# A change to a kernel

A Trainium2 kernel in raw Bass. Each change is traced through the code before it is run; then its result is given, and at the end why.

## The inputs

From the reference program:

~~~python
D_MODEL = 2048
BATCH = 1
SEQ = 256
DEPTH = 1
DEC_BATCH = 8
DEC_SEQ = 1
PAST_LEN = 256
PAGE_SIZE = 128
N_META = 16
SB_HEADS = 16
SB_HEAD_DIM = 64
D_ATTN = SB_HEADS * SB_HEAD_DIM
SB_SCALE = SB_HEAD_DIM ** -0.5
SB_BIAS_INIT = -7.0
Q_BLOCK = 128
D_CONV = D_MODEL // 2
CONV_WIDTH = 31
PEER_HEADS = 8
PEER_N_KEYS = 128
PEER_N_EXPERTS = PEER_N_KEYS * PEER_N_KEYS
PEER_QUERY_DIM = 256
PEER_HALF = PEER_QUERY_DIM // 2
PEER_TOPK = 16
PEER_TOKEN_CHUNK = 128
IN_COLS = 3 * D_ATTN + 2 * D_CONV + 2 * D_MODEL
SPLITS = (D_ATTN, 2 * D_ATTN, 3 * D_ATTN, 3 * D_ATTN + 2 * D_CONV, 3 * D_ATTN + 2 * D_CONV + D_MODEL)
RMS_EPS = 1e-6
LN_EPS = 1e-5
kernel_name = "hybrid_stickbreak_conformer_peer_step"
_drawn_inputs = setup_inputs
def setup_inputs(seed: int = 0) -> dict:
    key = jax.random.key(seed)
    ks = jax.random.split(key, 24)
    n_pages = PAST_LEN // PAGE_SIZE
    n_used = DEC_BATCH * n_pages
    n_pool = n_used + (n_used + 3) // 4
    f32 = jnp.float32
    def nrm(k, shape, scale):
        return jax.random.normal(k, shape, f32) * scale
    page_table = jax.random.permutation(ks[0], n_pool)[:n_used].reshape(DEC_BATCH, n_pages).astype(jnp.int32)
    return {
        'x_prompt': nrm(ks[1], (BATCH, SEQ, D_MODEL), 1.0),
        'x_sample': nrm(ks[2], (DEC_BATCH, DEC_SEQ, D_MODEL), 1.0),
        'cache_k': nrm(ks[3], (DEPTH, n_pool, PAGE_SIZE, SB_HEADS, SB_HEAD_DIM), 1.0),
        'cache_v': nrm(ks[4], (DEPTH, n_pool, PAGE_SIZE, SB_HEADS, SB_HEAD_DIM), 1.0),
        'state_conv': nrm(ks[5], (DEPTH, DEC_BATCH, CONV_WIDTH - 1, D_CONV), 0.5),
        'page_table': page_table,
        'meta_tokens': nrm(ks[6], (N_META, D_MODEL), 1.0),
        'norm_mix_g': 1.0 + nrm(ks[7], (DEPTH, D_MODEL), 0.02),
        'w_in': nrm(ks[8], (DEPTH, D_MODEL, IN_COLS), D_MODEL ** -0.5),
        'sb_bias': SB_BIAS_INIT + nrm(ks[22], (DEPTH, SB_HEADS), 0.1),
        'w_dw': nrm(ks[9], (DEPTH, CONV_WIDTH, D_CONV), CONV_WIDTH ** -0.5),
        'b_dw': nrm(ks[10], (DEPTH, D_CONV), 0.02),
        'conv_ln_g': 1.0 + nrm(ks[11], (DEPTH, D_CONV), 0.02),
        'conv_ln_b': nrm(ks[12], (DEPTH, D_CONV), 0.02),
        'w_branch_attn': nrm(ks[13], (DEPTH, D_ATTN, D_MODEL), D_ATTN ** -0.5),
        'w_branch_conv': nrm(ks[14], (DEPTH, D_CONV, D_MODEL), D_CONV ** -0.5),
        'w_out': nrm(ks[15], (DEPTH, D_MODEL, D_MODEL), D_MODEL ** -0.5),
        'norm_ffn_g': 1.0 + nrm(ks[16], (DEPTH, D_MODEL), 0.02),
        'w_query': nrm(ks[17], (DEPTH, D_MODEL, PEER_HEADS * PEER_QUERY_DIM), D_MODEL ** -0.5),
        'sub_keys': nrm(ks[18], (DEPTH, 2, PEER_N_KEYS, PEER_HALF), PEER_HALF ** -0.5),
        'expert_u': nrm(ks[19], (DEPTH, PEER_N_EXPERTS, D_MODEL), D_MODEL ** -0.5),
        'expert_v': nrm(ks[20], (DEPTH, PEER_N_EXPERTS, D_MODEL), 0.5 * PEER_HEADS ** -0.5),
        'norm_final_g': 1.0 + nrm(ks[21], (D_MODEL,), 0.02),
    }
def setup_inputs(seed=0):
    import zlib
    import numpy as np
    out = dict(_drawn_inputs(seed))
    spreads = {}
    factors = {'cache_k': 3.058,
     'cache_v': 2.873,
     'sb_bias': 8.0,
     'b_dw': 3.749,
     'conv_ln_g': 4.952,
     'conv_ln_b': 5.439,
     'w_branch_attn': 2.854,
     'norm_ffn_g': 4.301,
     'norm_final_g': 2.759}
    for name, (base, spread) in spreads.items():
        noise = np.random.default_rng([zlib.crc32(name.encode()), seed]).standard_normal(out[name].shape)
        drawn = base * np.exp(spread * noise) if base else spread * noise
        out[name] = __import__('jax').numpy.asarray(drawn.astype(out[name].dtype))
    for name, factor in factors.items():
        out[name] = (out[name] * factor).astype(out[name].dtype)
    return out
~~~

## The kernel

This version passes the check below. Parts that the changes do not touch are left out, as marked.

~~~python
from contextlib import ExitStack
import concourse.bass as bass
from concourse import mybir
F32 = mybir.dt.float32
F32R = mybir.dt.float32r
U32 = mybir.dt.uint32
I32 = mybir.dt.int32
ACT = mybir.ActivationFunctionType
ALU = mybir.AluOpType
AX_X = mybir.AxisListType.X
P = 128
D = 2048
KD = D // P
SEQ, DEC, META = 256, 8, 16
LIVE = SEQ + DEC
NT = LIVE + META
HEADS, HD = 16, 64
DA = HEADS * HD
KA = DA // P
DC = 1024
KC = DC // P
# ... lines 22 to 24 left out
NK = 128
RMS_EPS, LN_EPS = 1e-6, 1e-5
HALF = 8
QT = HALF // 2
RAW, SPLIT = 4, 4
AHEAD = 3
T_IN, T_BR, T_OUT, T_QRY = 72, 16, 16, 16
PAIR_ATT = 24
PAIR_Q, PAIR_V, PAIR_GLU, PAIR_IN = 4, 12, 20, T_IN // 2
PAIR_BR = PAIR_IN + T_BR // 2
PAIR_OUT = PAIR_BR + T_OUT // 2
PAIR_QRY = PAIR_OUT + T_QRY // 2
PAIR_U = PAIR_QRY + NK // 2
# ... lines 38 to 41 left out
TG = 32
TD = LIVE - TG
# ... lines 44 to 55 left out
def program(nc, ctx, weights, xT, gains, u_tiles, expert_v, v_rows, cache_k, cache_v, stateT, page_table, sb_bias,
          w_dwT, conv_vecs, sub_keysT, yT, kvT, conv_p, conv_s):
    at = {}
# ... lines 59 to 64 left out
        at[name] = -(-(offset + size) // 32) * 32
        return t
    raw = place("raw", 0, [P, RAW, HALF, P])
    hi = [place(f"hi{s}", at["raw"] + 2048 * s, [P, QT, P], F32R) for s in range(SPLIT)]
    lo = [place(f"lo{s}", at["hi3"] + 2048 * s, [P, QT, P], F32R) for s in range(SPLIT)]
# ... lines 70 to 74 left out
    eps = place("eps", at["bias"], [P, 2])
# ... lines 76 to 94 left out
    X = 38400
    assert early <= X
    gates = place("gates", X, [P, 2 * KD, LIVE])
    h2 = [place("h2_hi", X, [P, KD, LIVE], F32R), place("h2_lo", X + 16896, [P, KD, LIVE], F32R)]
# ... lines 99 to 101 left out
    attn = place("attn", at["yc"], [P, KA, LIVE])
# ... lines 103 to 125 left out
    GH = 4
# ... lines 127 to 152 left out
    QK = at["attn"]
    at_p = [place("at_hi", QK, [P, KA, LIVE], F32R), place("at_lo", QK + 8448, [P, KA, LIVE], F32R)]
# ... lines 155 to 158 left out
    work2 = place("work2", W2, [P, 4, LIVE])
    acc2 = place("acc2", at["work2"], [P, LIVE])
    rstd2 = place("rstd2", at["acc2"], [P, LIVE])
    root2 = place("root2", at["rstd2"], [P, LIVE])
# ... lines 163 to 203 left out
    whl = [place(f"whl{s}", at["scratch"] + 1856 * s, [P, 2, TD], F32R) for s in range(2)]
# ... lines 205 to 212 left out
    ps = ctx.enter_context(nc.psum_tensor("ps", [P, 8, 512], F32))
# ... lines 214 to 220 left out
    raw_in = [[sem(f"raw_in{s}_{r}") for r in range(2)] for s in range(RAW)]
    hi_done, lo_done, mm_done = sem("hi_done"), sem("lo_done"), sem("mm_done")
    tile_free = [sem("tile_free0"), sem("tile_free1")]
    vec_step = sem("vec_step")
    act_step = sem("act_step")
    steps = {"vec": 0, "act": 0}
    def vchain(ins):
        steps["vec"] += 1
        ins.then_inc(vec_step, 1)
    def vwait(dve):
        dve.wait_ge(vec_step, steps["vec"])
    a_halves = weights
    def load_half(sp, c, s, src):
        for r in range(2):
            sp.wait_ge(hi_done, 2 * c + r + 1)
            sp.wait_ge(lo_done, 2 * c + r + 1)
            sp.dma_start(raw[:, s, QT * r:QT * r + QT].rearrange("p a b -> p (a b)"),
                         src[:, QT * P * r:QT * P * (r + 1)]).then_inc(raw_in[s][r], 16)
    def raw_quarter(k):
        return raw[:, k // 2 % RAW, QT * (k % 2):QT * (k % 2) + QT]
    def split_hi(act, q0, k):
        act.wait_ge(raw_in[k // 2 % RAW][k % 2], 2 * q0 + 16 * (k // (2 * RAW)) + 16)
        act.wait_ge(mm_done, q0 + k + 1)
        nc.scalar.copy(hi[k % SPLIT][:], raw_quarter(k)).then_inc(hi_done, 1)
    def split_lo(dve, q0, k):
        dve.wait_ge(hi_done, q0 + k + 2 * RAW + 1)
        dve.wait_ge(mm_done, q0 + k + 1)
        nc.vector.tensor_tensor(lo[k % SPLIT][:], raw_quarter(k), hi[k % SPLIT][:].bitcast(F32),
                                ALU.subtract).then_inc(lo_done, 1)
    def tile_done(eng, i, b):
        eng.wait_ge(mm_done, 8 * i + 4 * b + 4 + SPLIT)
    def quarter_products(pe, q0, k, out, rhs, first, n, start, stop):
        pe.wait_ge(hi_done, q0 + k + 2 * RAW + 1)
        for j in range(QT):
            a = hi[k % SPLIT][:, j]
            pe.matmul(out, a, rhs[0][:, first + j, 0:n], start=start and j == 0, stop=False)
            pe.matmul(out, a, rhs[1][:, first + j, 0:n], start=False, stop=False)
        pe.wait_ge(lo_done, q0 + k + 2 * RAW + 1)
        for j in range(QT):
            m = pe.matmul(out, lo[k % SPLIT][:, j], rhs[0][:, first + j, 0:n], start=False,
                          stop=stop and j == QT - 1)
        m.then_inc(mm_done, 1)
    def pe_tile(pe, i, b, rhs, n, bank=None):
        for r in range(4):
            quarter_products(pe, 8 * i, 4 * b + r, ps[:, b if bank is None else bank, 0:n], rhs, QT * r, n,
                             r == 0, r == 3)
    def pe_pairs(pe, first, last, rhs, n):
        with pe.Fori(first, last) as i:
            for b in range(2):
                pe.wait_ge(tile_free[b], i + 1)
# ... lines 271 to 281 left out
    sq_ready, sq_used, sum_ready, root_ready = sem("sq_ready"), sem("sq_used"), sem("sum_ready"), sem("root_ready")
    norm_ready, norm_hi, norm_lo = sem("norm_ready"), sem("norm_hi"), sem("norm_lo")
    CALL = (None, 0, KC, KC + KD)
    CALL_N = KD
# ... lines 286 to 291 left out
    def pe_sum(pe, total, call, tiles, n):
        pe.wait_ge(sq_used, call + tiles)
        pe.matmul(ps[:, 7, 0:n], ones[:], total[:, 0:n], start=True, stop=True).then_inc(sum_ready, 1)
    def act_root(act, rt, nth, dim, e, n, at_bank=7):
        act.wait_ge(sum_ready, nth)
# ... lines 297 to 313 stand in the diff
                                       scalar=gain[:, g, j:j + 1] if isinstance(j, int) else gain[:, g, bass.ds(j, 1)],
                                       in1=rs[:, 0:n], op0=ALU.mult, op1=ALU.mult).then_inc(norm_ready, 1)
    def norm_hi_part(act, parts, slots, s, j, count, n):
        act.wait_ge(norm_ready, count + 1)
        nc.scalar.copy(parts[0][:, j, 0:n], slots[:, s, 0:n]).then_inc(norm_hi, 1)
    def norm_lo_part(dve, parts, slots, s, j, count, n):
        dve.wait_ge(norm_hi, count + 1)
        nc.vector.tensor_tensor(parts[1][:, j, 0:n], slots[:, s, 0:n], parts[0][:, j, 0:n].bitcast(F32),
                                ALU.subtract).then_inc(norm_lo, 1)
    def pe_tile_follow(pe, i, b, rhs, n, ready, count):
        for r in range(4):
            pe.wait_ge(ready, count + QT * (r + 1))
            quarter_products(pe, 8 * i, 4 * b + r, ps[:, b, 0:n], rhs, QT * r, n, r == 0, r == 3)
# ... lines 327 to 340 left out
    bd_made, bd_ready, at_hi, at_lo = sem("bd_made"), sem("bd_ready"), sem("at_hi"), sem("at_lo")
# ... lines 342 to 346 left out
    t_added, a_ready, o_ready, o_done = sem("t_added"), sem("a_ready"), sem("o_ready"), sem("o_done")
    act_go, pe_go, dve_go = sem("act_go"), sem("pe_go"), sem("dve_go")
    NG = HEADS // GH
# ... lines 350 to 353 left out
        return NORM_AT.index(step) if step in NORM_AT else None
    GATE_TILES = 2 * (PAIR_IN - PAIR_GLU)
# ... lines 356 to 366 left out
        both = [fresh.pop(0)]
# ... lines 368 to 370 left out
    tap_order.append([(KC - 1, 0)])
    tap_at = {t: n for n, t in enumerate(t for part in tap_order for t in part)}
    rest = []
    for j in range(KC):
        left = [k for k in range(1, TAPS) if (j, k) not in tap_at]
        rest += [((m + 0.5) / len(left), j, k) for m, k in enumerate(left)]
    rest = [(j, k) for _, j, k in sorted(rest)]
# ... lines 378 to 383 stand in the diff
        return t[:, 256 * slot(i):256 * slot(i) + 256]
    def last_of(t, i):
        return t[:, 1024 + P * slot(i):1024 + P * slot(i) + P]
    def main_bank(i):
        return ps[:, 2 + i % 2, 256 * (i // 2):256 * (i // 2) + 256]
# ... lines 389 to 404 stand in the diff
            def stream(first, last):
                with sp.Fori(first, last) as i:
                    for s in range(RAW):
                        load_half(sp, 4 * i + s, s, a_halves[4 * i + s])
            stream(1, PAIR_V + 2)
            for b in range(2):
                sp.wait_ge(tile_free[b], PAIR_V + 1)
            sp.dma_start(kvT.rearrange("(j p) t -> p j t", p=P), qkv[:, KA:3 * KA, :]).then_inc(kv_done, 16)
# ... lines 413 to 422 stand in the diff
            pool.sem_inc(tile_free[0], 1)
            pool.sem_inc(tile_free[1], 1)
            nc.gpsimd.memset(ones[:], 1.0).then_inc(fill0, 1)
            nc.gpsimd.memset(eps[:, 0:1], RMS_EPS).then_inc(fill0, 1)
            nc.gpsimd.memset(eps[:, 1:2], LN_EPS).then_inc(fill0, 1)
# ... lines 428 to 432 left out
            for j in range(KC):
                nc.gpsimd.memset(cv[:, j, 0:PADC], 0.0).then_inc(const_ready, 1)
            pool.wait_ge(const_ready, 5 + KC)
# ... lines 436 to 448 left out
            pool.wait_ge(tile_free[0], PAIR_Q + 1)
            pool.wait_ge(tile_free[1], PAIR_Q + 1)
# ... lines 451 to 459 left out
            pool.wait_ge(const_ready, 10 + KC)
# ... lines 461 to 486 left out
            pool.wait_ge(tile_free[0], PAIR_V + 1)
            pool.wait_ge(tile_free[1], PAIR_V + 1)
# ... lines 489 to 506 left out
        def _(act):
            act.sem_inc(hi_done, 2 * RAW)
# ... lines 509 to 520 left out
            def copy_out(b):
                def f(i):
                    nc.scalar.copy(qkv[:, 2 * i + b, :], ps[:, b, 0:NT]).then_inc(tile_free[b], 1)
                return f
            def glu_gate(i):
                act.wait_ge(glu_done, i - PAIR_V + 1)
                nc.scalar.activation(sg[:], ps[:, 0, 0:NT], ACT.Sigmoid).then_inc(tile_free[0], 1)
            def gate_out(i, b):
                nc.scalar.copy(gates[:, 2 * (i - PAIR_GLU) + b, :], ps[:, b, 0:LIVE]).then_inc(tile_free[b], 1)
            def hi_one(t, r):
                split_hi(act, 8 * (PAIR_GLU + t // 2), 4 * (t % 2) + AHEAD + r)
            def out(t):
                tile_done(act, PAIR_GLU + t // 2, t % 2)
                gate_out(PAIR_GLU + t // 2, t % 2)
            def gate_tile(t):
                for r in range(4):
                    hi_one(t, r)
                out(t)
# ... lines 539 to 598 left out
            for g in range(NG):
# ... lines 600 to 620 left out
                nc.scalar.copy(sp_hi[:], e[:]).then_inc(sp_parts, 1)
# ... lines 622 to 624 left out
                gate_tile(t + 4)
                hi_one(t + 5, 0)
                exp_t(g)
                for r in (1, 2, 3):
                    hi_one(t + 5, r)
                out(t + 5)
                if g == NG - 1:
                    act.wait_ge(z_ready, 2 * NG)
                    act.wait_ge(last_ready, 2 * NG)
                    act.wait_ge(zm_ready, NG)
                    act.wait_ge(o_done, 3)
# ... lines 636 to 642 stand in the diff
            pe.sem_inc(mm_done, SPLIT)
            pe.wait_ge(fill0, 3)
            for _ in range(5):
                pe.matmul(ps[:, 6, :].rearrange("p (a b) -> p a b", a=4), ones[:], spread(ones[:], 1, 4),
                          start=True, stop=True)
            pe_tile_follow(pe, 0, 0, h2, LIVE, raw_h_lo, 0)
            pe_tile(pe, 0, 1, h2, LIVE)
            for r in range(4):
                quarter_products(pe, 8, r, ps[:, 2, 0:LIVE], h2, QT * r, LIVE, r == 0, r == 3)
                if r == LATER - 1:
                    pe.wait_ge(x_sum, 3)
                    for j in range(QT):
                        m = pe.matmul(ps[:, 7, 0:NT], ones[:], sqs[:, j, :], start=j == 0, stop=j == QT - 1)
# ... lines 656 to 664 stand in the diff
                m = pe.transpose(ps[0:DEC, 2 + j // 4, P * (j % 4):P * (j % 4) + P], qkv[:, j, SEQ:LIVE], ident[:])
            m.then_inc(q_tr, 1)
            pe_tile(pe, PAIR_Q, 1, h, NT)
            pe_pairs(pe, PAIR_Q + 1, PAIR_V, h, NT)
            def gate_tile(t):
                pe.wait_ge(tile_free[t % 2], PAIR_GLU + t // 2 + 1)
                pe_tile(pe, PAIR_GLU + t // 2, t % 2, h, LIVE)
            def head(g, i):
                r, j = HD * (i % 2), 2 * g + i // 2
                return qkv[r:r + HD, j], qkv[r:r + HD, KA + j]
            def values(g):
                pe.wait_ge(o_done, g + 1)
# ... lines 677 to 761 left out
            for i in range(PAIR_V, PAIR_GLU):
                for b in range(2):
                    pe.wait_ge(tile_free[b], i + 1)
# ... lines 765 to 789 left out
        def _(dve):
# ... lines 791 to 802 left out
            def q_out(t):
                tile_done(dve, t // 2, t % 2)
                bank = t if t < 4 else t % 2
# ... lines 806 to 908 left out
            for i in range(PAIR_K, PAIR_GLU):
                b = i - PAIR_K
                for k in range(8):
# ... lines 912 to 916 left out
                    if i == PAIR_SOFT and k == 0:
# ... lines 918 to 920 left out
                        vwait(dve)
# ... lines 922 to 926 left out
                    if i == PAIR_SOFT + 1 and k == 4:
# ... lines 928 to 934 left out
                        vwait(dve)
# ... lines 936 to 957 left out
            def state_conv(js):
                for j in js:
                    old = st[:, DEC * PADC * j:DEC * PADC * (j + 1)].rearrange("p (b t) -> p b t", t=PADC)
                    vchain(nc.vector.tensor_tensor(stp[:], old, spread(dw[:, j, 0:PADC], 1, DEC), ALU.mult))
                    vwait(dve)
                    vchain(nc.vector.tensor_reduce(yc[:, j, SEQ:LIVE], stp[:], AX_X, ALU.add))
                    vwait(dve)
            def state_newest():
# ... lines 966 to 970 left out
                vwait(dve)
# ... lines 972 to 990 left out
            def softplus_lo(g):
                dve.wait_ge(sp_parts, 2 * g + 1)
                nc.vector.tensor_tensor(sp_lo[:], e[:], sp_hi[:].bitcast(F32), ALU.subtract).then_inc(sp_parts, 1)
# ... lines 994 to 1000 left out
            def keep_outputs(g):
                dve.wait_ge(o_ready, g + 1)
                nc.vector.tensor_copy(attn[:, 2 * g:2 * g + 2, 0:SEQ],
                                      ps[:, 6, :].rearrange("p (j t) -> p j t", j=2)).then_inc(o_done, 1)
# ... lines 1005 to 1008 left out
            for t in range(GATE_TILES):
# ... lines 1010 to 1020 left out
                elif t - 1 in Z_AFTER or t - 1 in O_AFTER:
# ... lines 1022 to 1024 left out
                    if t - 1 in O_AFTER:
                        keep_outputs(O_AFTER.index(t - 1))
                    if t - 1 in Z_AFTER:
                        g = Z_AFTER.index(t - 1)
# ... lines 1029 to 1032 left out
                        one_tap(o)
                    lo_one(t, 2)
                    for o in taps[4:len(taps) // 2 + 2]:
                        one_tap(o)
# ... lines 1037 to 1042 stand in the diff
                        lo_one(t, r)
                        for o in taps[2 * r:2 * r + 2]:
                            one_tap(o)
                        if r == 2:
                            softplus(g)
                elif t - 4 in Z_AFTER:
                    g = Z_AFTER.index(t - 4)
                    for r in range(4):
                        lo_one(t, r)
                        for o in taps[2 * r:2 * r + 2]:
                            one_tap(o)
                        if r == 2:
# ... lines 1055 to 1063 stand in the diff
                    nc.vector.tensor_tensor(at_p[1][:, 0:KA // 2], attn[:, 0:KA // 2],
                                            at_p[0][:, 0:KA // 2].bitcast(F32), ALU.subtract).then_inc(at_lo, 1)
    cv_hi, cv_lo = sem("cv_hi"), sem("cv_lo")
    sig_done, x_back = sem("sig_done"), sem("x_back")
# ... lines 1068 to 1076 left out
    def mid_sync(sp):
        sp.dma_start(x[:], xT).then_inc(x_back, 16)
        def stream(first, last):
            with sp.Fori(first, last) as i:
                for s in range(RAW):
                    load_half(sp, 4 * i + s, s, a_halves[4 * i + s])
        stream(PAIR_IN + 1, PAIR_BR + 1)
        sp.wait_ge(at_lo, 2)
        sp.dma_start(skT, sub_keysT).then_inc(sk_in, 16)
        stream(PAIR_BR + 1, PAIR_OUT + 1)
        sp.wait_ge(x2_done, KD)
# ... lines 1088 to 1092 left out
    def mid_gpsimd(pool):
# ... lines 1094 to 1099 left out
        for j in range(1, KC):
            pool_sum(pool, acc2, work2, j, CALL[1], LIVE)
        pool.wait_ge(sum_ready, 2)
        nc.gpsimd.memset(acc2[:], 0.0).then_inc(acc_zero, 1)
        pool.wait_ge(acc_zero, 1)
        with pool.Fori(0, KD // 2) as i:
            for b in range(2):
                pool.wait_ge(sq_ready, CALL[2] + 2 * i + b + 1)
                pool.wait_ge(sq_used, CALL[2] + 2 * i + b)
# ... lines 1109 to 1116 stand in the diff
        sigmoid(0)
        for m in range(32):
            split_hi(act, 8 * (PAIR_IN + m // 8), m % 8 + AHEAD)
            if m in (0, 1):
                sigmoid(1 + m)
            if 4 <= m < 8:
                for j in (2 * (m - 4), 2 * (m - 4) + 1):
# ... lines 1124 to 1126 left out
                    nc.scalar.square(work2[:, j % 4, :], yc[:, j, :]).then_inc(sq_ready, 1)
# ... lines 1128 to 1136 left out
            if m in (23, 25):
                js = slice(KC // 2 * ((m - 23) // 2), KC // 2 * ((m - 23) // 2 + 1))
                act.wait_ge(silu_done, KC)
                nc.scalar.copy(cv_p[0][:, js], yc[:, js]).then_inc(cv_hi, 1)
        with act.Fori(PAIR_CV, PAIR_BR) as i:
            for b in range(2):
# ... lines 1143 to 1145 left out
                nc.scalar.copy(mx[0][:, bass.ds(2 * n, 2), :], gates[:, bass.ds(2 * n, 2), :]).then_inc(mx_hi, 1)
        with act.Fori(PAIR_BR, PAIR_OUT) as i:
            for b in range(2):
                four(split_hi, act, i, b)
                t = 2 * (i - PAIR_BR) + b
                act.wait_ge(x2_done, t + 1)
                act.sem_inc(act_go, 1)
                nc.scalar.activation(raw2[0][:, t, :], x[:, t, 0:LIVE], ACT.Copy, scale=gain[:, 1, bass.ds(t, 1)])\
                    .then_inc(raw2_hi, 1)
# ... lines 1155 to 1166 stand in the diff
                for k in range(4):
                    split_hi(act, 8 * i, 4 * b + AHEAD + k)
                    if k == 0:
                        norm_hi_part(act, h2, work2, b, j, CALL_N + j, LIVE)
    def mid_tensor(pe):
        def branch_tile(i, b, rhs):
            for r in range(4):
                quarter_products(pe, 8 * i, 4 * b + r, ps[:, 2 * b + r // 2, 0:LIVE], rhs,
                                 QT * (r % 2), LIVE, r % 2 == 0, r % 2 == 1)
        for n in range(8):
# ... lines 1177 to 1186 stand in the diff
                branch_tile(i, b, at_p)
            if n == 2:
                pe_sum(pe, acc2, CALL[1], KC, LIVE)
        pe.wait_ge(cv_lo, 2)
        with pe.Fori(PAIR_CV, PAIR_BR) as i:
            for b in range(2):
                pe.wait_ge(tile_free[b], i + 1)
                branch_tile(i, b, cv_p)
        pe.wait_ge(tile_free[0], PAIR_BR + 1)
        pe_tile_follow(pe, PAIR_BR, 0, mx, LIVE, mx_lo, 0)
        pe.wait_ge(tile_free[1], PAIR_BR + 1)
        pe_tile(pe, PAIR_BR, 1, mx, LIVE)
        pe_pairs(pe, PAIR_BR + 1, PAIR_OUT, mx, LIVE)
        def scores(i, b):
            pe.wait_ge(tile_free[b], i + 2)
            pe.wait_ge(sc_done, 2 * (i - PAIR_OUT) + b + 1)
            for t in range(RT):
                m = pe.matmul(ps[:, 2 + b, P * t:P * t + P], qry[:, b, P * t:P * t + P], skT[:, b, :],
                              start=True, stop=True)
            m.then_inc(sc_ready, 1)
        pe.wait_ge(sk_in, 16)
# ... lines 1208 to 1220 stand in the diff
        pe.wait_ge(norm_lo, CALL_N + KD)
        pe.wait_ge(tile_free[0], PAIR_QRY + 1)
        for r in range(4):
            if r == 2:
                scores(PAIR_QRY - 1, 1)
            quarter_products(pe, 8 * PAIR_QRY, r, ps[:, 0, 0:LIVE], h2, QT * r, LIVE, r == 0, r == 3)
        pe.wait_ge(dec_query, 2 * PH)
        for q in range(2):
            m = pe.matmul(ps[0:PH * DEC, 4, NK * q:NK * q + NK], qdec[:, q].rearrange("p h t -> p (h t)"),
# ... lines 1230 to 1239 stand in the diff
            if m == 4:
                dve.wait_ge(mu_ready, 1)
            if 4 <= m < 8:
                for j in (2 * (m - 4), 2 * (m - 4) + 1):
                    nc.vector.scalar_tensor_tensor(out=yc[:, j, :], in0=ps[:, 6, 0:LIVE], scalar=-1.0 / DC,
                                                   in1=yc[:, j, :], op0=ALU.mult, op1=ALU.add)\
                        .then_inc(cen_done, 1)
            if m == 13:
                dve_rstd(dve, LIVE, root2, rstd2, tmp2, 2, DC, 1)
            if 14 <= m < 18:
                for j in (2 * (m - 14), 2 * (m - 14) + 1):
                    nc.vector.tensor_tensor(yc[:, j, :], yc[:, j, :], rstd2[:], ALU.mult).then_inc(nrm_done, 1)
            if m in (24, 26):
                js = slice(KC // 2 * ((m - 24) // 2), KC // 2 * ((m - 24) // 2 + 1))
                dve.wait_ge(cv_hi, (m - 24) // 2 + 1)
                nc.vector.tensor_tensor(cv_p[1][:, js], yc[:, js], cv_p[0][:, js].bitcast(F32),
                                        ALU.subtract).then_inc(cv_lo, 1)
            if m % 4 == 3:
# ... lines 1258 to 1260 left out
                nc.vector.tensor_tensor(gates[:, 2 * n:2 * n + 2, :], gates[:, 2 * n:2 * n + 2, :],
                                        ps[:, 2 * b:2 * b + 2, 0:LIVE], ALU.mult).then_inc(tile_free[b], 1)
        dve.wait_ge(sig_done, 2 * KD // SIG)
        dve.wait_ge(tile_free[0], PAIR_CV + 1)
        dve.wait_ge(tile_free[1], PAIR_CV + 1)
        with dve.Fori(PAIR_CV, PAIR_BR) as i:
            for b in range(2):
# ... lines 1268 to 1270 left out
                nc.vector.tensor_tensor(t2[:], gates[:, bass.ds(2 * n + KD, 2), :], ps[:, 2 * b:2 * b + 2, 0:LIVE],
                                        ALU.mult).then_inc(t1_done, 1)
# ... lines 1273 to 1275 left out
                dve.sem_inc(tile_free[b], 1)
# ... lines 1277 to 1281 left out
        with dve.Fori(PAIR_BR, PAIR_OUT) as i:
            for b in range(2):
# ... lines 1284 to 1289 left out
                dve.sem_inc(tile_free[b], 1)
                dve.wait_ge(raw2_hi, t + 1)
                dve.sem_inc(dve_go, 1)
                nc.vector.scalar_tensor_tensor(out=raw2[1][:, t, :], in0=x[:, t, 0:LIVE],
                                               scalar=gain[:, 1, bass.ds(t, 1)],
                                               in1=raw2[0][:, t, :].bitcast(F32), op0=ALU.mult,
                                               op1=ALU.subtract).then_inc(raw2_lo, 1)
        dve.sem_inc(sc_done, 2)
        def query_out(i, b):
            tile_done(dve, i, b)
            head = i - PAIR_OUT if isinstance(i, int) else bass.ds(i - PAIR_OUT, 1)
            nc.vector.tensor_tensor(qdec[:, b, head, :], ps[:, b, SEQ:LIVE],
                                    rstd2[:, SEQ:LIVE] if isinstance(i, int) else rstd2[:, SEQ:LIVE].unsqueeze(1),
                                    ALU.mult).then_inc(dec_query, 1)
            nc.vector.tensor_tensor(qry[:, b, 0:SEQ], ps[:, b, 0:SEQ], rstd2[:, 0:SEQ], ALU.mult)\
                .then_inc(tile_free[b], 1)
        def keep_scores(q, b):
            dve.wait_ge(sc_ready, q + 1)
            nc.vector.tensor_copy(sc_all[:, 0:2, q, :], ps[:, 2 + b, 0:256]).then_inc(half_scores, 1)
# ... lines 1309 to 1322 stand in the diff
            for b in range(2):
                j = 2 * (i - PAIR_OUT) + b
                dve.wait_ge(norm_hi, CALL_N + j - 1)
                dve.wait_ge(norm_lo, CALL_N + j - 1)
                dve.sem_inc(dve_go, 1)
                norm_scaled(x, work2, b, j, 1, rstd2, LIVE)
                for k in range(4):
                    split_lo(dve, 8 * i, 4 * b + AHEAD + k)
                    if k == 1:
                        norm_lo_part(dve, h2, work2, b, j, CALL_N + j, LIVE)
# ... lines 1333 to 1347 left out
    y_done, acc_hi, acc_lo = sem("y_done"), sem("acc_hi"), sem("acc_lo")
# ... lines 1349 to 1358 left out
    C0 = 4 * PAIR_U
# ... lines 1360 to 1363 left out
    def bank(j):
        return (j + 2) % 8
    def gather_rows(n):
        index = gidx[:, 1 + n // TG, n % TG:n % TG + 1]
        nc.gpsimd.indirect_dma_start(gat[n % 2][:], None, v_rows,
                                     bass.IndirectOffsetOnAxis(ap=index, axis=0)).then_inc(gat_in[n % 2], 16)
# ... lines 1370 to 1401 left out
    def experts_sync(sp):
# ... lines 1403 to 1429 left out
        def stream(first, last):
            with sp.Fori(first, last) as i:
                for s in range(RAW):
                    load_half(sp, C0 + 4 * i + s, s, expert_v[0, 4 * i + s])
# ... lines 1434 to 1565 left out
    def experts_vector(dve):
# ... lines 1567 to 1658 left out
        def soft_first():
            nc.vector.tensor_copy(sums[:, 0], sc[:, :, :, 0]).then_inc(soft, 1)
            dve.wait_ge(soft, 1)
            nc.vector.tensor_tensor(sc, sc, spread(sums[:, 0], 3, PK), ALU.subtract).then_inc(soft, 1)
        def soft_second():
# ... lines 1664 to 1668 left out
            nc.vector.tensor_tensor(sc, sc, spread(sums[:, 1], 3, PK), ALU.mult).then_inc(soft, 1)
        def transposed():
            dve.wait_ge(tr_ready, 1)
            nc.vector.tensor_scalar(cT[:, 0], ps[:, 2, 0:TD], -1.0, None, ALU.mult).then_inc(ch_done, 1)
            nc.vector.tensor_copy(wT[:, 0], ps[:, 4, 0:TD]).then_inc(ch_done, 1)
            nc.vector.tensor_copy(cT[:, 1], ps[:, 3, 0:TD]).then_inc(ch_done, 1)
            dve.wait_ge(ch_done, 3)
            nc.vector.tensor_tensor(wT[:, 1], ps[:, 4, 0:TD], wT[:, 0].bitcast(F32), ALU.subtract).then_inc(ch_done, 1)
            dve.wait_ge(ch_done, 4)
        def sel_from_choices():
            nc.vector.tensor_scalar(poff[:, 0:1], part[:, 0:1], float(TD - 104), None, ALU.add).then_inc(sel_made, 1)
            nc.vector.tensor_tensor(mod8.rearrange("p (h t) -> p h t", t=DEC),
                                    ident[:].rearrange("p (h t) -> p h t", t=DEC),
                                    spread(iota[:, 0:DEC], 1, P // DEC), ALU.mult).then_inc(sel_seen, 1)
# ... lines 1683 to 1688 left out
            nc.vector.scalar_tensor_tensor(out=gsel[:, 1], in0=first, scalar=float(NK), in1=second,
                                           op0=ALU.mult, op1=ALU.add).then_inc(sel_made, 1)
            nc.vector.scalar_tensor_tensor(out=gsel[:, 0], in0=second, scalar=float(P), in1=first,
                                           op0=ALU.mult, op1=ALU.add).then_inc(sel_seen, 1)
            dve.wait_ge(sel_seen, 3)
            dve.wait_ge(sel_made, 2)
            for t in range(2):
                nc.vector.tensor_scalar(gsel[:, 0, t], gsel[:, 0, t], float(LIVE), poff[:, t:t + 1],
                                        ALU.mult, ALU.add).then_inc(sel_made, 1)
# ... lines 1698 to 1718 left out
        def times_up(i, h):
# ... lines 1720 to 1722 left out
            nc.vector.tensor_tensor(wv, wv, urg[:, h % 2], ALU.mult).then_inc(w_mul, 1)
        def w_part(c, p, i, k):
            dve.wait_ge(whi_done, c + 1)
            dve.wait_ge(mm_done, 2 * C0 + 2 * c + 2)
            nc.vector.tensor_tensor(whl[k % 2][:, 1], W[:, chunk(i, k), :], whl[k % 2][:, 0].bitcast(F32),
                                    ALU.subtract).then_inc(wlo_done, 1)
        def add_rows(p, n, j, b, nth):
            dve.wait_ge(gat_in[b], 16 * nth + 16)
            dve.wait_ge(gat_used, n + 1)
            nc.vector.scalar_tensor_tensor(out=gacc[:, p], in0=gat[b][:], scalar=gw[:, bass.ds(j, 1)],
                                           in1=gacc[:, p], op0=ALU.mult, op1=ALU.add).then_inc(gat_used, 1)
        loaded = [False]
        def between(p, i, k):
            if i is None:
                dve.wait_ge(gu_in, 16 * TG)
                nc.vector.tensor_tensor(gw[:], gu[:], gch[:, 2], ALU.mult).then_inc(gw_made, 1)
# ... lines 1739 to 1753 left out
            elif isinstance(i, int) and i == 0 and k % 2:
                a = k - 1
                dve.wait_ge(acc_lo, 4)
                dve.wait_ge(acc_hi, 4)
# ... lines 1758 to 1768 left out
        def after_pass(p):
            if p == 0:
                dve.wait_ge(x2_in, 16 * KD)
            def hi_part(m):
                a = HALF * p + 2 * m
                nc.vector.tensor_tensor(x2[:, a:a + 2, 0:TD], x2[:, a:a + 2, 0:TD], ps[:, bank(2 * m):bank(2 * m) + 2, 0:TD],
                                        ALU.add).then_inc(acc_hi, 1)
            def lo_part(m):
                a = HALF * p + 2 * m
                dve.wait_ge(acc_hi, a // 2 + 1)
# ... lines 1779 to 1785 stand in the diff
                hi_part(m + 1)
                if p == 1:
                    lo_part(m)
                    lo_part(m + 1)
        for i in (PAIR_R, PAIR_R + 1):
            for k in range(8):
                split_lo(dve, 8 * i, AHEAD + k)
# ... lines 1793 to 1824 left out
        for q in range(4):
            dve.wait_ge(fin_gain, HALF if q < 2 else KD if q == 3 else KD - 4)
            nc.vector.tensor_tensor(x2[:, 4 * q:4 * q + 4, :], x2[:, 4 * q:4 * q + 4, :],
                                    spread(fin_r[:, 1], 1, 4), ALU.mult).then_inc(y_done, 1)
    def experts_tensor(pe):
        pe.sem_inc(g_ready, 2)
        pe.sem_inc(g_used, 2)
        pe.wait_ge(tile_free[1], PAIR_QRY + 1)
# ... lines 1833 to 1849 left out
        with pe.Fori(0, GP) as p:
            i = p + PAIR_G
            for c in range(2):
                pe.wait_ge(tile_free[c], i + 1)
                for r in range(4):
                    quarter_products(pe, 8 * i, 4 * c + r, ps[:, c, 0:LIVE], h2, QT * r, LIVE, r == 0, r == 3)
# ... lines 1856 to 1893 stand in the diff
        for j in range(HALF):
            pe.wait_ge(fin_sq, HALF + j // 2 + 1)
            m = pe.matmul(ps[:, bank(0), 0:LIVE], ones[:], half_sum[:, j, :], start=False, stop=j == HALF - 1)
        m.then_inc(sum_ready, 1)
# ... lines 1898 to 1978 left out
~~~

## The check

Each version is built for the chip and then run in the instruction-level simulator with its race detector on. The run must end, and the outputs must be finite and agree with the reference within bounds. A version can fail by a data race, a semaphore race, a deadlock, NaN or inf, wrong values, a read of memory that it has not written, or a refusal by the build. The simulator fills memory that was never written with NaN and refuses most reads of bytes that still belong to an earlier tile.

## Change 1, to the kernel above

~~~diff
--- before.py
+++ after.py
@@ -297,17 +297,18 @@
         nc.scalar.activation(rt[:, 0:n], ps[:, at_bank, 0:n], ACT.Sqrt, bias=eps[:, e:e + 1],
                              scale=1.0 / dim).then_inc(root_ready, 1)
     def dve_rstd(dve, n, rt, rs, tp, nth, dim, e, at_bank=7):
+        dve.wait_ge(sum_ready, nth)
+        vchain(nc.vector.tensor_scalar(tp[:, 0:n], ps[:, at_bank, 0:n], 1.0 / dim, eps[:, e:e + 1], ALU.mult, ALU.add))
         dve.wait_ge(root_ready, nth)
         vchain(nc.vector.reciprocal(rs[:, 0:n], rt[:, 0:n]))
         vwait(dve)
-        vchain(nc.vector.tensor_scalar(rt[:, 0:n], ps[:, at_bank, 0:n], 1.0 / dim, eps[:, e:e + 1], ALU.mult, ALU.add))
-        vchain(nc.vector.tensor_tensor(tp[:, 0:n], rs[:, 0:n], rs[:, 0:n], ALU.mult))
+        vchain(nc.vector.scalar_tensor_tensor(out=rt[:, 0:n], in0=rs[:, 0:n], scalar=-0.5, in1=rs[:, 0:n],
+                                              op0=ALU.mult, op1=ALU.mult))
         vwait(dve)
-        vchain(nc.vector.tensor_tensor(tp[:, 0:n], tp[:, 0:n], rt[:, 0:n], ALU.mult))
+        vchain(nc.vector.tensor_tensor(rt[:, 0:n], rt[:, 0:n], tp[:, 0:n], ALU.mult))
         vwait(dve)
-        vchain(nc.vector.tensor_scalar(tp[:, 0:n], tp[:, 0:n], -0.5, 1.5, ALU.mult, ALU.add))
-        vwait(dve)
-        vchain(nc.vector.tensor_tensor(rs[:, 0:n], rs[:, 0:n], tp[:, 0:n], ALU.mult))
+        vchain(nc.vector.scalar_tensor_tensor(out=rs[:, 0:n], in0=rt[:, 0:n], scalar=1.5, in1=rs[:, 0:n],
+                                              op0=ALU.add, op1=ALU.mult))
         vwait(dve)
     def norm_scaled(src, slots, s, j, g, rs, n):
         nc.vector.scalar_tensor_tensor(out=slots[:, s, 0:n], in0=src[:, j, 0:n],
@@ -378,6 +379,9 @@
     TAPS_DONE = len(tap_at)
     tap_at.update({t: TAPS_DONE + n for n, t in enumerate(rest)})
     TAPS_LEFT = len(rest)
+    TAPS_IN = 3 * [7, 6, 6, 4, 4, 4, 6, 7] + [8, 8, 7, 5, 4, 4, 6, 2]
+    STATE_AT = [1, 2, 6, 9, 10, 14, 17, 18]
+    assert sum(TAPS_IN) >= TAPS_LEFT and len(STATE_AT) == KC
     def slot(i):
         return 2 * (i % 2) + i // 2
     def main_of(t, i):
@@ -389,16 +393,21 @@
     def last_bank(i):
         return ps[:, 4, P * slot(i):P * slot(i) + P]
     def taps_of(t):
-        return range(TAPS_LEFT * t // GATE_TILES, TAPS_LEFT * (t + 1) // GATE_TILES)
+        ends = [min(TAPS_LEFT, sum(TAPS_IN[:n])) for n in (t, t + 1)]
+        return range(*ends)
     with nc.Block() as block:
         @block.sync
         def _(sp):
+            def first_quarter(n):
+                s, r = n // 2, n % 2
+                sp.dma_start(raw[:, s, QT * r:QT * r + QT].rearrange("p a b -> p (a b)"),
+                             a_halves[s][:, QT * P * r:QT * P * (r + 1)]).then_inc(raw_in[s][r], 16)
             sp.dma_start(gain[:], gains).then_inc(gain_in, 16)
             for c in range(4):
                 sp.dma_start(x[:, QT * c:QT * c + QT], xT[:, QT * c:QT * c + QT]).then_inc(x_in[c], 16)
-                for r in range(2):
-                    sp.dma_start(raw[:, c, QT * r:QT * r + QT].rearrange("p a b -> p (a b)"),
-                                 a_halves[c][:, QT * P * r:QT * P * (r + 1)]).then_inc(raw_in[c][r], 16)
+                first_quarter(c)
+            for n in range(4, 2 * RAW):
+                first_quarter(n)
             for t, src in ((dw, w_dwT), (cvec, conv_vecs), (bias, sb_bias), (pages, page_table)):
                 sp.dma_start(t[:], src).then_inc(vec_in, 16)
             sp.dma_start(st[:, 0:KC * DEC * PADC], stateT.rearrange("p j b t -> p (j b t)")).then_inc(vec_in, 16)
@@ -413,10 +422,10 @@
             stream(PAIR_V + 2, PAIR_GLU + 2)
             sp.wait_ge(conv_done, 3 * KC)
             sp.dma_start(conv_p.rearrange("(j p) t -> p j t", p=P), cv[:, :, META + SEQ:]).then_inc(kv_done, 16)
-            stream(PAIR_GLU + 2, PAIR_ATT + 2)
+            stream(PAIR_GLU + 2, PAIR_IN - 1)
             sp.wait_ge(st_new, 1)
             sp.dma_start(conv_s.rearrange("p j b t -> p (j b t)"), st[:, 1:KC * DEC * PADC + 1]).then_inc(kv_done, 16)
-            stream(PAIR_ATT + 2, PAIR_IN + 1)
+            stream(PAIR_IN - 1, PAIR_IN + 1)
             sp.wait_ge(kv_done, 16 * 3)
         @block.gpsimd
         def _(pool):
@@ -636,7 +645,12 @@
                     act.wait_ge(d_vec, 3)
                     nc.scalar.copy(at_p[0][:, 0:KA // 2], attn[:, 0:KA // 2]).then_inc(at_hi, 1)
                 gate_tile(t + 6)
-                gate_tile(t + 7)
+                for r in range(4):
+                    hi_one(t + 7, r)
+                if g == NG - 1:
+                    act.wait_ge(o_done, NG + 1)
+                    nc.scalar.copy(at_p[0][:, KA // 2:KA], attn[:, KA // 2:KA]).then_inc(at_hi, 1)
+                out(t + 7)
         @block.tensor
         def _(pe):
             pe.sem_inc(o_done, 1)
@@ -656,9 +670,8 @@
                     m.then_inc(sum_ready, 1)
             pe_tile(pe, 1, 1, h2, LIVE, 3)
             pe_pairs(pe, 2, PAIR_Q, h2, LIVE)
-            pe.wait_ge(norm_lo, KD)
             pe.wait_ge(tile_free[0], PAIR_Q + 1)
-            pe_tile(pe, PAIR_Q, 0, h, NT)
+            pe_tile_follow(pe, PAIR_Q, 0, h, NT, norm_lo, 0)
             pe.wait_ge(tile_free[1], PAIR_Q + 1)
             pe.wait_ge(const_ready, 10 + KC)
             for j in range(KA):
@@ -1037,6 +1050,10 @@
                     lo_one(t, 3)
                     for o in taps[len(taps) // 2 + 2:]:
                         one_tap(o)
+                    if t == GATE_TILES - 1:
+                        dve.wait_ge(at_hi, 2)
+                        nc.vector.tensor_tensor(at_p[1][:, KA // 2:KA], attn[:, KA // 2:KA],
+                                                at_p[0][:, KA // 2:KA].bitcast(F32), ALU.subtract).then_inc(at_lo, 1)
                 elif t - 3 in Z_AFTER:
                     g = Z_AFTER.index(t - 3)
                     for r in range(4):
@@ -1055,9 +1072,9 @@
                             softplus_lo(g)
                 else:
                     tap_tile(t)
-                if 2 <= t < 6:
-                    state_conv(range(2 * (t - 2), 2 * (t - 1)))
-                if t == 6:
+                if t in STATE_AT:
+                    state_conv([STATE_AT.index(t)])
+                if t == STATE_AT[-1] + 4:
                     state_newest()
                 if t == GATE_TILES - 3:
                     dve.wait_ge(at_hi, 1)
@@ -1109,8 +1126,6 @@
                 pool.sem_inc(pool_go, 1)
                 nc.gpsimd.tensor_tensor(acc2[:], acc2[:], work2[:, b, :], ALU.add).then_inc(sq_used, 1)
     def mid_scalar(act):
-        js = slice(KA // 2, KA)
-        nc.scalar.copy(at_p[0][:, js], attn[:, js]).then_inc(at_hi, 1)
         def sigmoid(q):
             t = slice(SIG * q, SIG * (q + 1))
             nc.scalar.activation(gates[:, t, :], gates[:, t, :], ACT.Sigmoid).then_inc(sig_done, 1)
@@ -1155,12 +1170,14 @@
                 act.wait_ge(sq_used, CALL[2] + t - 1)
                 act.sem_inc(act_go, 1)
                 nc.scalar.square(work2[:, b, :], x[:, t, 0:LIVE]).then_inc(sq_ready, 1)
+        nc.scalar.activation(root2[:, 0:2], eps[:], ACT.Sqrt)
         four(split_hi, act, PAIR_OUT, 0)
+        split_hi(act, 8 * PAIR_OUT, 4 + AHEAD)
         act_root(act, root2, 3, D, 0, LIVE)
-        for k in range(4):
+        for k in range(1, 4):
             split_hi(act, 8 * PAIR_OUT, 4 + AHEAD + k)
-            if k < 2:
-                norm_hi_part(act, h2, work2, k, k, CALL_N + k, LIVE)
+            if k < 3:
+                norm_hi_part(act, h2, work2, k - 1, k - 1, CALL_N + k - 1, LIVE)
         with act.Fori(PAIR_OUT + 1, PAIR_QRY) as i:
             for b in range(2):
                 j = 2 * (i - PAIR_OUT) + b
@@ -1177,10 +1194,8 @@
             i, b = PAIR_IN + n // 2, n % 2
             pe.wait_ge(tile_free[b], i + 1)
             if n == 0:
-                for r in range(4):
-                    pe.wait_ge(at_lo, min(r + 1, 2))
-                    quarter_products(pe, 8 * i, r, ps[:, r // 2, 0:LIVE], at_p, QT * (r % 2), LIVE,
-                                     r % 2 == 0, r % 2 == 1)
+                pe.wait_ge(at_lo, 2)
+                branch_tile(i, b, at_p)
                 pe.wait_ge(mean_step, KC - 1)
                 pe.matmul(ps[:, 6, 0:LIVE], ones[:], acc2[:], start=True, stop=True).then_inc(mu_ready, 1)
             else:
@@ -1208,13 +1223,13 @@
         pe.wait_ge(tile_free[0], PAIR_OUT + 1)
         pe_tile_follow(pe, PAIR_OUT, 0, raw2, LIVE, raw2_lo, 0)
         pe_sum(pe, acc2, CALL[2], KD, LIVE)
-        def query_tile(i, b):
+        def query_tile(i, b, at=2):
             pe.wait_ge(tile_free[b], i + 1)
             for r in range(4):
-                if r == 2:
+                if r == at:
                     scores(i if b else i - 1, 1 - b)
                 quarter_products(pe, 8 * i, 4 * b + r, ps[:, b, 0:LIVE], raw2, QT * r, LIVE, r == 0, r == 3)
-        query_tile(PAIR_OUT, 1)
+        query_tile(PAIR_OUT, 1, 3)
         with pe.Fori(PAIR_OUT + 1, PAIR_QRY) as i:
             for b in range(2):
                 query_tile(i, b)
@@ -1230,10 +1245,6 @@
                           skT[:, q, :], start=True, stop=True)
         m.then_inc(dec_scored, 1)
     def mid_vector(dve):
-        js = slice(KA // 2, KA)
-        dve.wait_ge(at_hi, 2)
-        nc.vector.tensor_tensor(at_p[1][:, js], attn[:, js], at_p[0][:, js].bitcast(F32),
-                                ALU.subtract).then_inc(at_lo, 1)
         for m in range(32):
             n = m // 4
             split_lo(dve, 8 * (PAIR_IN + m // 8), m % 8 + AHEAD)
@@ -1309,14 +1320,15 @@
             dve.wait_ge(half_scores, q + 1)
             dve.sem_inc(sc_done, 1)
         four(split_lo, dve, PAIR_OUT, 0)
+        split_lo(dve, 8 * PAIR_OUT, 4 + AHEAD)
         dve_rstd(dve, LIVE, root2, rstd2, tmp2, 3, D, 0)
         query_out(PAIR_OUT, 0)
-        for k in range(4):
-            if k < 2:
-                norm_scaled(x, work2, k, k, 1, rstd2, LIVE)
+        for k in range(1, 4):
             split_lo(dve, 8 * PAIR_OUT, 4 + AHEAD + k)
-            if 1 <= k < 3:
-                norm_lo_part(dve, h2, work2, k - 1, k - 1, CALL_N + k - 1, LIVE)
+            if k > 1:
+                norm_lo_part(dve, h2, work2, k - 2, k - 2, CALL_N + k - 2, LIVE)
+            if k < 3:
+                norm_scaled(x, work2, k - 1, k - 1, 1, rstd2, LIVE)
         keep_scores(0, 0)
         query_out(PAIR_OUT, 1)
         with dve.Fori(PAIR_OUT + 1, PAIR_QRY) as i:
@@ -1779,7 +1791,7 @@
                 nc.vector.tensor_tensor(x2[:, a:a + 2, :], x2[:, a:a + 2, :],
                                         ps[:, bank(2 * m):bank(2 * m) + 2, TD:TD + LIVE], ALU.add).then_inc(acc_done, 1)
             for m in (0, 2):
-                dve.wait_ge(mm_done, 2 * C0 + 2 * NK * (p + 1) + SPLIT - 1 + m // 2)
+                dve.wait_ge(mm_done, 2 * C0 + 2 * NK * (p + 1) + SPLIT - (1 + p) * (1 - m // 2))
                 hi_part(m)
                 if p == 0:
                     dve.wait_ge(acc_lo, m + 1)
@@ -1856,38 +1868,42 @@
                     if 4 * c + r in G_AT:
                         group(2 * p + c, c)
         pe_pairs(pe, PAIR_G + GP, PAIR_U, h2, LIVE)
-        def f(c, k, start, stop, again=False):
+        def f(c, k, r, start, stop, again=False):
             pe.wait_ge(wlo_done, c + 1)
-            for r in range(2):
-                pe.wait_ge(hi_done, 2 * C0 + 2 * c + r + 2 * RAW + 1)
-                a, b = hi[(2 * k + r) % SPLIT], lo[(2 * k + r) % SPLIT]
-                for j in range(QT):
-                    if again and j % 2 == 0:
-                        pe.wait_ge(acc_hi, (QT * r + j) // 2 + 1)
-                        pe.wait_ge(acc_lo, 2 * r + 2)
-                    if isinstance(c, int) and c == 0 and r == 1 and j >= 2:
-                        pe.wait_ge(tile_free[j - 2], PAIR_U + 1)
-                    pe.matmul(ps[:, bank(QT * r + j), 0:2 * TD], a[:, j], whl[k % 2][:].rearrange("p a n -> p (a n)"),
-                              start=start, stop=False, skip_group_check=True)
-                pe.wait_ge(lo_done, 2 * C0 + 2 * c + r + 2 * RAW + 1)
-                for j in range(QT):
-                    m = pe.matmul(ps[:, bank(QT * r + j), 0:TD], b[:, j], whl[k % 2][:, 0], start=False, stop=stop,
-                                  skip_group_check=True)
-                m.then_inc(mm_done, 1)
+            pe.wait_ge(hi_done, 2 * C0 + 2 * c + r + 2 * RAW + 1)
+            a, b = hi[(2 * k + r) % SPLIT], lo[(2 * k + r) % SPLIT]
+            for j in range(QT):
+                if again and j % 2 == 0:
+                    pe.wait_ge(acc_hi, (QT * r + j) // 2 + 1)
+                    pe.wait_ge(acc_lo, 2 * r + 2)
+                if isinstance(c, int) and c == 0 and r == 1 and j >= 2:
+                    pe.wait_ge(tile_free[j - 2], PAIR_U + 1)
+                pe.matmul(ps[:, bank(QT * r + j), 0:2 * TD], a[:, j], whl[k % 2][:].rearrange("p a n -> p (a n)"),
+                          start=start, stop=False, skip_group_check=True)
+            pe.wait_ge(lo_done, 2 * C0 + 2 * c + r + 2 * RAW + 1)
+            for j in range(QT):
+                m = pe.matmul(ps[:, bank(QT * r + j), 0:TD], b[:, j], whl[k % 2][:, 0], start=False, stop=stop,
+                              skip_group_check=True)
+            m.then_inc(mm_done, 1)
         pe.wait_ge(g_used, GROUPS + 2)
         for p in range(2):
             for k in range(4):
-                f(NK * p + k, k, k == 0, False, p == 1 and k == 0)
+                for r in range(2):
+                    f(NK * p + k, k, r, k == 0, False, p == 1 and k == 0)
             with pe.Fori(1, NK // 4 - 1) as i:
                 for k in range(4):
-                    f(NK * p + 4 * i + k, k, False, False)
-            for k in range(4):
-                if k == 3:
+                    for r in range(2):
+                        f(NK * p + 4 * i + k, k, r, False, False)
+            ends = [(k, r) for k in range(4) for r in range(2)]
+            if p == 1:
+                ends = ends[0:4] + [(2, 0), (3, 0), (2, 1), (3, 1)]
+            for n, (k, r) in enumerate(ends):
+                if n == (6 if p == 0 else 4):
                     pe.wait_ge(gat_used, TG * (p + 1) + 1)
                     for j in range(HALF):
                         pe.matmul(ps[:, bank(j), 2 * TD:TD + LIVE], gacc[:, p, P * j:P * j + P], same[:],
                                   start=False, stop=True, skip_group_check=True)
-                f(NK * p + NK - 4 + k, k, False, k == 3)
+                f(NK * p + NK - 4 + k, k, r, False, k == 3)
         pe.wait_ge(half_total, 2)
         pe.wait_ge(acc_done, 5)
         pe.matmul(ps[:, bank(0), 0:LIVE], ones[:], ust[0][:], start=True, stop=False)
~~~

### Trace

1. The diff, hunk by hunk.
   - `dve_rstd`: `tp` is filled from the PSUM bank before `root_ready`, and the Newton step takes fewer instructions.
   - `TAPS_IN`, `STATE_AT` and `taps_of` set a new tap and state schedule.
   - `first_quarter` reorders the first weight DMAs.
   - The `conv_s` store moves from pair 26 to pair 35.
   - The second halves of `at_p[0]` and `at_p[1]` move from the mid phase into gate tile 31.
   - Tile `PAIR_Q`,0 follows `norm_lo` quarter by quarter.
   - The state work is spread out, with `state_newest` at t = 22.
   - A 2-column Sqrt into `root2` is added, and splits move around `act_root` and `dve_rstd`.
   - `branch_tile` for n = 0 waits for `at_lo` 2, and the first `scores` moves to r = 3.
   - The last four expert products of pass 1 are reordered, with a new `mm_done` threshold.

2. `dve_rstd` arithmetic. `tp = v/dim + eps`, `rs = 1/root`, `rt = -0.5*rs*rs`, `rt = rt*tp`, `rs = (rt+1.5)*rs`. This is the same Newton step as before. The first `vwait` covers both the `tp` write and the reciprocal, because both go through `vchain`, and each later read has its own `vwait`. `rt` is overwritten only after the reciprocal has been waited for. In-place `rs` is elementwise. The values hold.

3. Do the two engines now meet on bank 7? `act_root` and the new `tensor_scalar` both start from `sum_ready >= nth`, and both read `ps[:, at_bank, 0:n]`. Previously DVE read after `root_ready`, hence after the ACT read. Now nothing orders the two reads. The Trainium skill's PSUM page counts ACT read against DVE read on one bank and quadrant as a collision on silicon. As memory accesses they are two reads with no write, so no bytes depend on their order. Whether the race detector treats a pair of reads as a bank conflict is not shown. This stays as a risk, not as a proven failure.

4. First DMAs. `first_quarter(n)` with n = 0..7 gives (s,r) = (0,0),(0,1),…,(3,1). Each pair has its own `raw_in[s][r]` and is raised once by 16, with the same source and slot as before. Only the issue order differs, and all eight are issued.

5. Taps. One row of `TAPS_IN` sums to 44 in both forms, so the total is 176, and the assert demands that it cover `TAPS_LEFT`. `taps_of` uses consecutive ends, so no tap is lost or doubled. Lengths reach at most 8. The four-step branches take `taps[2*r:2*r+2]`, which covers 8. In the branch with `taps[4:len//2+2]`, length 8 gives 4:6 and 6:, length 4 gives two empty slices, and length 2 gives 4:3 and 3:, both empty. The lines for the first taps and `tap_tile` are left out.

6. State. The eight entries of `STATE_AT` give j = 0..7. `stp` is waited for before and after each reduce. `state_newest` runs at t = 22, which is pair 31. SP reaches `st_new` after loading pair 34, and those loads need quarters of pair 33 split, which lies past t = 22. There is no cycle. The `conv_s` store is still waited for by `kv_done` 48. Later owners of `st` and `stp` bytes stand in lines left out.

7. `pe_tile_follow(..., norm_lo, 0)` waits for 4, 8, 12 and 16, while quarter r reads `h` blocks 4r..4r+3. The last wait equals `KD`, so the transposes that follow keep their order.

8. The second `at_p` half. ACT waits `o_done >= NG + 1` = 5, which is one initial increment plus four from `keep_outputs`. Could ACT and DVE wait on each other? ACT issues all four splits of tile 31 before waiting. DVE reaches `keep_outputs(3)` after earlier splits of that tile and waits for `at_hi` 2 only after `lo_one(t, 3)`. PE's last values do not need `out(31)`. The chain ends. DVE's new code sits in the branch for `t - 1 in O_AFTER`, so t = 31 must enter it. The definition of `O_AFTER` is left out, and the eight-tile period on ACT agrees with 30 for the last group.

9. Does that half overwrite live bytes? `at_hi` is 8*264*4 = 8448 bytes from `QK`, and `at_lo` is the next 8448. Before the first half ACT already waits for `z_ready` and `last_ready` 2·NG, `zm_ready` NG and `d_vec` 3, so score reads are behind it. What lies at `QK` is left out. If it is `qkv` (8960 bytes per section), the span of 16896 ends before V at 17920. PE's `at_lo` 2 then covers both halves, and `at_hi` and `at_lo` each reach 2 once.

10. The extra Sqrt writes `root2[:, 0:2]` and `act_root` writes it again. Between them stand splits whose `hi_done` PE needs for quarter 3 of tile `PAIR_OUT`,0, before `pe_sum` raises `sum_ready` 3. The ACT queue is strict FIFO by the skill, so the rewrite comes after. DVE's call-2 use lies far behind, past the `x2_done` waits. `eps` has both columns set.

11. `PAIR_OUT`,1. Split 7 needs product 3, which comes before `pe_sum`. PE does quarters 4, 5 and 6 with splits already made, then `scores` waits for `query_out`, which DVE reaches after `dve_rstd`. Splits 8, 9 and 10 need products 4, 5 and 6, all before `scores`. For k = 1, 2, 3 DVE does split 8, scaled 0; split 9, lo 0, scaled 1; split 10, lo 1. ACT's hi parts 0 and 1 follow scaled 0 and scaled 1. Nothing circles.

12. Expert end, p = 1: (0,0),(0,1),(1,0),(1,1),(2,0),(3,0),(2,1),(3,1). The slots `hi[0],hi[2],hi[1],hi[3]` are all live. The last split needs only products through (1,1), and `whl[1]` for chunk 3 needs chunk 1. No later quarter relies on the count order. DVE waits for SPLIT-2 for m = 0: (3,0) is then done, so the r = 0 banks are complete, and at SPLIT all is done. For p = 0 the values are SPLIT-1 and SPLIT, as before. `gat_used` is now awaited before (2,0), and the printed DVE waits ahead of its last increment do not need (2,0). The placement of the final buffers is left out.

13. Forecast. No printed line gives a certain fault. The riskiest new access is DVE's read of bank 7 beside ACT's. `dve.wait_ge(sum_ready, nth)` orders it after the PE write, and the rest is read against read. The unseen aliases around `at_p`, `st` and the final buffers come next. A pass is the more likely result, with a reported race as the main alternative.

Verdict before the run: it passes the check (chance of passing: 66 in 100).

### Result

The version failed with a data race.

~~~text
PsumBankConflict: PSUM bank conflict (core 0): Activation READ(ps) and the earlier DVE READ(ps) both use PSUM bank 7, partitions 0-31, and nothing orders them: the earlier instruction is DVE instruction #39 and engine Activation is only synchronized with DVE instructions through #34.
Prior Instruction I-5584 : DVE TensorScalarPtr wait:S[sum_ready]>=1 out=[dt.float32@tmp_92_set:[[280, 128], [1, 280]]] in=[dt.float32@ps_set+3584:[[4096, 128], [1, 280]], 0.00048828125, dt.float32@eps_63_set:[[2, 128], [1, 1]]] op0=AluOpType.mult reverse0=False op1=AluOpType.add reverse1=False apply_transpose=False is_tensor_scalar_addr=False is_scalar_tensor_tensor=False is_tensor_tensor_scan=False negate_second_output=False  update:S[vec_step]++1
Current Instruction I-856 : ACT Activation wait:S[sum_ready]>=1 out=[dt.float32@root_91_set:[[280, 128], [1, 280]]] in=[dt.float32@ps_set+3584:[[4096, 128], [1, 280]], dt.float32@eps_63_set:[[2, 128], [1, 1]], 0.00048828125, 0] func=ActivationFunctionType.Sqrt  update:S[root_ready]++1
~~~

## Trying a fix

Step 3 found this pair and left it as a risk. The current instruction is the `act_root` Sqrt; the prior one, DVE #39, is the new `tensor_scalar` into `tp`. Both wait only for `sum_ready` >= 1 and read bank 7, while Activation is synchronized with DVE only through #34. The read must again follow `root_ready`; the shorter Newton step can stay.

~~~diff
--- before.py
+++ after.py
@@ -298,7 +298,6 @@
                              scale=1.0 / dim).then_inc(root_ready, 1)
     def dve_rstd(dve, n, rt, rs, tp, nth, dim, e, at_bank=7):
-        dve.wait_ge(sum_ready, nth)
+        dve.wait_ge(root_ready, nth)
         vchain(nc.vector.tensor_scalar(tp[:, 0:n], ps[:, at_bank, 0:n], 1.0 / dim, eps[:, e:e + 1], ALU.mult, ALU.add))
-        dve.wait_ge(root_ready, nth)
         vchain(nc.vector.reciprocal(rs[:, 0:n], rt[:, 0:n]))
         vwait(dve)
~~~

`root_ready` rises when the Sqrt completes, and the Sqrt itself waited for `sum_ready`, so the DVE read now follows both the PE write and the ACT read in every call. The same `vwait` still covers `tp` and the reciprocal, and the `vec_step` counts do not change. The message came early in the run, so a second fault around `at_p`, the early Sqrt, the state schedule or the reordered expert products may still be hidden; that is the main doubt. Chance of passing: 77 in 100.

The patched version passed the check.

The pass confirms that this order was the fault the check reported, and the check found no second fault behind it; the patched version was not run on a chip. The patch cures the fault by one moved line and one dropped wait. It gives up only the start of the bank read before `root_ready`; the shorter Newton step and the rest of the change stay. The printed code shows no other place to mend.

## Why change 1 failed

The Trainium skill's PSUM page gives the rule: two different engines that access one bank and 32-partition quadrant at the same time collide, reads against reads included. Before the change, `dve.wait_ge(root_ready, nth)` stood ahead of DVE's bank read, and that increment is attached to the Sqrt.

On a chip the failing version could fail as well: where the two reads overlap, the page reports `PSUM_COLLISION`, status 1004, and mostly wrong data for colliding readers. Whether they overlap in a given execution was not tested.

The trace in hindsight. Step 3 went wrong in its weighing. It found the exact pair and cited the page on collisions, then argued that "no bytes depend on their order" and left it as "a risk, not as a proven failure". Step 13 repeated it: "the rest is read against read". That assumed a race needs a write, yet by the page it cited colliding readers mostly get wrong data. So step 13's "No printed line gives a certain fault" is false too: the printed waits were enough to show that nothing orders the two reads.

Step 13 is right that `dve.wait_ge(sum_ready, nth)` orders the read after PE's write, but that wait does not order it against ACT.

Step 2's arithmetic holds, and the patched version keeps that Newton step. Step 5's counts recount correctly: 44 per row, 176 in all. The other risks named in step 13, aliases around `at_p`, `st` and the final buffers, lie in lines the patched version leaves as they are, and it passed.

To carry over. When a change moves a PSUM read ahead of a wait on another engine's reader, check that some semaphore still orders the two engines on that bank and quadrant. On one PSUM bank and quadrant, two reads by different engines conflict just as a read and a write do, unless something orders them.
